# A change to a kernel

A Trainium2 kernel in raw Bass. Each change is traced through the code before it is run; then its result is given, and at the end why.

## The inputs

From the reference program:

~~~python
D_MODEL = 1024
BATCH = 1
SEQ = 512
DEPTH = 1
EPS = 1e-6
CONV_WIDTH = 4
N_BRANCHES = 3
GMLP_WIDTH = D_MODEL
GMLP_GROUPS = 8
GMLP_GROUP_DIM = GMLP_WIDTH // GMLP_GROUPS
GMLP_CHUNK = 128
LRU_WIDTH = D_MODEL
LRU_HEADS = 8
LRU_HEAD_DIM = LRU_WIDTH // LRU_HEADS
LRU_C = 8.0
SSD_WIDTH = D_MODEL
SSD_HEAD_DIM = 64
SSD_HEADS = SSD_WIDTH // SSD_HEAD_DIM
SSD_GROUPS = 4
SSD_HEADS_PER_GROUP = SSD_HEADS // SSD_GROUPS
SSD_STATE = 128
SSD_CHUNK = 128
SSD_CONV_DIM = SSD_WIDTH + 2 * SSD_GROUPS * SSD_STATE
MLP_HIDDEN = 4 * D_MODEL
GMLP_IN = 2 * GMLP_WIDTH
LRU_IN = 2 * LRU_WIDTH
SSD_IN = SSD_WIDTH + SSD_CONV_DIM + SSD_HEADS
GATE_IN = N_BRANCHES * D_MODEL
D_IN = GMLP_IN + LRU_IN + SSD_IN + GATE_IN
SPLIT_POINTS = (GMLP_IN,
                GMLP_IN + LRU_IN,
                GMLP_IN + LRU_IN + SSD_WIDTH,
                GMLP_IN + LRU_IN + SSD_WIDTH + SSD_CONV_DIM,
                GMLP_IN + LRU_IN + SSD_IN)
DEPTH_2 = 2
MEM_LEN = 256
D_FF = 2816
def setup_inputs(seed=0):
    out = dict(first_inputs(seed))
    for name, value in second_inputs(seed + 1).items():
        if name != "x":
            out[name + "_2"] = value
    return out
def setup_inputs(seed=0):
    import zlib
    import numpy as np
    out = dict(_drawn_inputs(seed))
    spreads = {}
    factors = {'lru_b_r': 5.982,
     'lru_b_i': 3.912,
     'ffn1_norm_2': 5.429,
     'mix_norm_2': 3.491,
     'conf_dw_b_2': 6.214,
     'conf_ln_g_2': 36.245,
     'conf_ln_b_2': 36.623,
     'xa_norm_2': 8.0,
     'mem_norm_2': 8.0,
     'ffn2_norm_2': 8.0,
     'final_norm_2': 32.283}
    for name, (base, spread) in spreads.items():
        noise = np.random.default_rng([zlib.crc32(name.encode()), seed]).standard_normal(out[name].shape)
        drawn = base * np.exp(spread * noise) if base else spread * noise
        out[name] = __import__('jax').numpy.asarray(drawn.astype(out[name].dtype))
    for name, factor in factors.items():
        out[name] = (out[name] * factor).astype(out[name].dtype)
    return out
~~~

## The kernel

This version passes the check below. Parts that the changes do not touch are left out, as marked.

~~~python
from contextlib import ExitStack
import numpy as np
import concourse.bass as bass
from concourse import mybir
P = 128
S = 512
D = 1024
KT = D // P
NB = S // P
MEM = 256
EPS = 1e-6
LN_EPS_2 = 1e-5
# ... lines 13 to 56 left out
P0, NPAIR, KTS = {}, {}, {}
_at = 0
for _name, _n, _k in PHASES:
    P0[_name], NPAIR[_name], KTS[_name] = _at, _n, _k
# ... lines 61 to 66 left out
BANK = {}
# ... lines 68 to 109 left out
        self.sem, self.name, self.n = sem, name, 0
# ... lines 111 to 114 left out
    def at(self, *key):
        return Signal.marks.get((self.name, key), 1)
HALF = S // 2
BLOCKED = [f"down{_p}" for _p in range(3)] + [f"{_f}d{_l}{_i}" for _l in range(2) for _f in ("f1", "f2") for _i in range(2)]
BEFORE_BLOCKED = {PHASES[_i][0]: PHASES[_i + 1][0] for _i in range(len(PHASES) - 1) if PHASES[_i + 1][0] in BLOCKED}
A11, S1, S2, A12, S3, S4, A22 = range(7)
FIRST, MIX1, MIX2, SECOND, MIX3, THIRD, MIX4 = range(7)
D12, D12O, D32, D14 = range(4)
# ... lines 123 to 126 left out
def build_program(nc, A, out):
    names = [n for n, _, _ in PHASES]
    last_pair = TOTAL - 1
    with ExitStack() as ctx:
        def sb(name, shape, dt=F32):
            return ctx.enter_context(nc.sbuf_tensor(name, shape, dt))
        def sem(name):
            return ctx.enter_context(nc.semaphore(name))
# ... lines 135 to 156 left out
        mix_shape = [P, KT // 2, 4, HALF]
# ... lines 158 to 161 left out
        def at(off, *shape):
            n = int(np.prod(shape))
            assert off + n <= size, (off, shape, size)
            v = arena[:, off:off + n]
            if len(shape) == 1:
                return v
            dims = "abcd"[:len(shape)]
            return v.rearrange(f"p ({' '.join(dims)}) -> p {' '.join(dims)}", **dict(zip(dims[:-1], shape[:-1])))
# ... lines 170 to 173 left out
        G = [ctx.enter_context(nc.psum_tensor(f"G{i}", [P, S], F32)) for i in range(4)]
        B = [ctx.enter_context(nc.psum_tensor(f"B{i}", [P, S], F32)) for i in range(4)] + G
        s_load = [sem("s_load0"), sem("s_load1")]
        s_whi, s_wlo = sem("s_weights_hi"), sem("s_weights_lo")
        s_mm, s_free = sem("s_panels_multiplied"), sem("s_pairs_evacuated")
# ... lines 179 to 202 left out
        block_p = signal("s_block_product")
        sum_v, op_a, op_v = signal("s_weight_block_sum"), signal("s_weight_block_hi"), signal("s_weight_block_lo")
        seed_a, gone_v = signal("s_bank_seeded"), signal("s_block_evacuated")
# ... lines 206 to 275 left out
        def source(name, i):
            nk = KTS[name]
# ... lines 278 to 375 left out
        def rope_tile(key):
            kind_, t = key
            return {"q": lambda: cut(qkv, t), "k": lambda: cut(qkv, 4 + t), "qi": lambda: cut(qi, t), "ki": lambda: ki}[kind_]()
        cross_steps = [(x, b) for x in range(4) for b in range(NB)]
        def query_bank(l, k):
            return G[2 * (P0[f"xo{l}"] % 2) + k]
        def kv_bank(l, k):
            return G[2 * (P0[f"xk{l}"] % 2) + k]
# ... lines 384 to 396 left out
        block_sums = {S1: (19, 16), S2: (14, 17), S4: (15, 15)}
# ... lines 398 to 405 left out
        def slot(w, j, nk):
            s_ = j % 4
            return w[:, s_ // 2, 4 * (s_ % 2):4 * (s_ % 2) + nk // 2, :]
        def mlp_mix(p):
            v = arena[:, (10 + 2 * (p % 2)) * T:(12 + 2 * (p % 2)) * T]
            return [v[:, x * HALF:(x + 1) * HALF] for x in range(4)]
        def ffn_mix(q):
            return [tmp(b)[:, x:x + HALF] for b in (1 - q, 5 - q) for x in (0, HALF)]
        def last_mix(name):
# ... lines 415 to 422 stand in the diff
            load_x(sp, 0)
            load_x(sp, 1)
            for name in names:
                def load(i, n, q, landed):
                    if not isinstance(n, int) or n >= 2:
                        sp.wait_ge(s_wlo, 2 * n - 2)
                    for (ks, cs), src in source(name, i):
                        sp.dma_start(raw[:, q, ks, cs], src).then_inc(s_load[q], 16)
                    if (name, i) == ("v", 0):
# ... lines 432 to 439 left out
        def ssd_pe(pe, take, turn, panel_of_gb):
            rows_in, rest_in = (0,), (1, 2, 3, 6, 7, 0)
            def row(hh):
                g, r = hh // 4, hh % 4
                bank = take(("row", g, r), (ssd_v, ("seg", g, r)), rows_in)
# ... lines 445 to 447 left out
            for g in range(4):
# ... lines 449 to 454 left out
                bank = take(("cb", g), (ssd_v, ("cb", g)), rest_in)
# ... lines 456 to 462 left out
                for o in range(2):
                    bank = take(("st", g, o), (ssd_v, ("st", g, o)), rest_in)
# ... lines 465 to 468 left out
                for r in range(4):
                    if r % 2 == 0:
                        bank = take(("y", g, r // 2), (ssd_v, ("y", g, r // 2)), rest_in)
# ... lines 472 to 479 left out
                    if r % 2:
                        if r == 1:
                            pe.wait_ge(ssd_v.sem, ssd_v.at("st", g, 1))
                        carried = take(("carried", g, r // 2), (ssd_v, ("carried", g, r // 2)),
# ... lines 484 to 488 left out
        def dsa_pe(pe, l, take, turn, half_kv, rotate, part_of_mixed):
            score_in, turned_in, sums_in, out_in = (2, 3), ((6, 7), (4, 5))[P0[f"xk{l}"] % 2], (0,), ((1,), (0,))
            def scores(s):
# ... lines 492 to 495 left out
                pair_banks = [take(("s", l, s + x), (dsa_v, ("s", l, s + x)), score_in) for x in range(2)]
# ... lines 497 to 501 left out
            def sums(step):
                bank = take(("cln", l, step), (conv_v, ("stat", l, step)), sums_in)
# ... lines 504 to 507 left out
                        pe.wait_ge(conv_p.sem, conv_p.at("add", l, adds["conf", CONV_TAPS - 1, k]))
# ... lines 509 to 514 left out
            for i in range(-3, len(steps)):
# ... lines 516 to 525 left out
                if i >= 0:
# ... lines 527 to 529 left out
                    if hh == 0:
                        obank = take(("o", l, b), (dsa_v, ("o", l, b)), out_in[b % 2])
# ... lines 532 to 548 left out
        def cross_pe(pe, l, take, turn, half_query, part_of_output):
# ... lines 550 to 552 left out
            def scores(s):
# ... lines 554 to 556 left out
                bank = take(("xs", l, s), (xa_a, ("exp", l, s)), score_in)
# ... lines 558 to 562 left out
            for i in range(-3, len(cross_steps)):
# ... lines 564 to 569 left out
                if i >= 0:
# ... lines 571 to 573 left out
                    for d in range(2):
                        if b == 0:
                            out_banks[d] = take(("xo", l, x, d), (xa_v, ("lo", l, 2 * x + d)), out_in)
# ... lines 577 to 590 left out
        def _(pe):
# ... lines 592 to 600 left out
            def take(key, until, among=None):
                if among:
                    b = among[banks.get(among, 0) % len(among)]
                    banks[among] = banks.get(among, 0) + 1
                else:
                    b = banks["next"] % banks["count"]
                    banks["next"] += 1
                if banks["until"][b] is not None:
                    s_, k_ = banks["until"][b]
                    pe.wait_ge(s_.sem, s_.at(*k_))
                banks["until"][b] = until
                BANK[key] = b
                return B[b]
            def turn(key, blocks, until, among=None):
                bank, m = take(key, until, among), None
                for o, src in enumerate(blocks):
                    m = pe.transpose(bank[0:src.shape[1], o * P:o * P + src.shape[0]], src,
                                     ident[0:src.shape[0], 0:src.shape[0]])
                m.then_inc(full.sem, full.mark(*key))
# ... lines 620 to 628 left out
            def tile_order(name, i):
                return tuple(range(KTS[name]))
            def pair(name, i, n, q, first, second, width, ready=None, after=None):
                if not isinstance(n, int) or n >= 2:
                    pe.wait_ge(s_free, n - 1)
                for k, (hi, lo) in enumerate((first, second)):
                    pe.wait_ge(s_wlo, 2 * n + (k + 1))
                    panel(k, G[2 * q + k], hi, lo, tile_order(name, i if isinstance(i, int) else 1), width, ready if isinstance(i, int) and i == 0 else None)\
# ... lines 637 to 645 left out
            def blocks(name):
                nk, (hi, lo) = KTS[name], inner_of(name)
                late = (P0[name] - 1) % 2
                def product(i, m, bank, tiles, start):
                    j, ins = 7 * i + m, None
                    w_h, w_l = slot(w_hi, j, nk), slot(w_lo, j, nk)
                    for p in tiles:
                        if i == 0 and m in (FIRST, SECOND, THIRD):
                            kt = 2 * p + (m != FIRST)
                            pe.wait_ge(s_yl, BASE[name][2] - (nk - 1 - kt))
                        elif i == 0:
                            pe.wait_ge(mix_lo_v.sem, mix_lo_v.at(name, p, {MIX1: D12, MIX2: D12O, MIX3: D32, MIX4: D14}[m]))
                        if m in (FIRST, SECOND, THIRD):
                            x0 = (2 * p + (m != FIRST)) * S + (HALF if m == THIRD else 0)
                            b_h, b_l = hi[:, x0:x0 + HALF], lo[:, x0:x0 + HALF]
                        else:
                            kind_ = {MIX1: D12, MIX2: D12O, MIX3: D32, MIX4: D14}[m]
                            b_h, b_l = m_hi[:, p, kind_, :], m_lo[:, p, kind_, :]
                        for t, (a, b) in enumerate(((w_h, b_h), (w_h, b_l), (w_l, b_h))):
                            ins = pe.matmul(bank[:, 0:HALF], a[:, p, :], b, start=start and p == 0 and t == 0,
                                            stop=p == nk // 2 - 1 and t == 2, skip_group_check=True)
                    if tiles[-1] == nk // 2 - 1 and m < MIX4:
                        ins.then_inc(block_p.sem, block_p.mark(name, i, m))
                    elif tiles[-1] == nk // 2 - 1:
# ... lines 670 to 687 stand in the diff
                    if i:
                        product(i, MIX2, x, every, False)
                        pe.wait_ge(op_v.sem, op_v.at(name, i, A12))
                        product(i, SECOND, y, every, False)
                    else:
                        product(i, MIX2, x, every[:-1], False)
                        pe.wait_ge(op_v.sem, op_v.at(name, i, A12))
                        product(i, SECOND, y, every[:-2], False)
                        product(i, MIX2, x, every[-1:], False)
                        product(i, SECOND, y, every[-2:], False)
                    pe.wait_ge(op_v.sem, op_v.at(name, i, S3))
                    pe.wait_ge(seed_a.sem, seed_a.at(name, i, "z"))
                    product(i, MIX3, z, every, False)
# ... lines 701 to 709 stand in the diff
                pe.matmul(bank[:, 0:n], ones, stat[:, 0:n], start=True, stop=True)\
                  .then_inc(full.sem, full.mark("norm", r))
            def by_tile(sig, key, panel_=0):
                def ready(k, kt):
                    if k == panel_:
                        pe.wait_ge(sig.sem, sig.at(*key, kt))
                return ready
            def sums_after_first(r):
                return lambda i, k: norm_pe(r) if (i, k) == (0, 0) else None
# ... lines 719 to 725 left out
            def turn_params(b):
                n = sum(c for _, c in BATCHES[b])
# ... lines 728 to 735 left out
            for kt in range(KT):
                pe.wait_ge(norm_v.sem, norm_v.at("lo", 0, kt))
                for t, (a, b) in enumerate(((w_hi, n_hi), (w_hi, n_lo), (w_lo, n_hi))):
                    m = pe.matmul(G[0][0:16, :], a[:, 1, kt, 0:16], b[:, kt * S:(kt + 1) * S],
                                  start=(kt == 0 and t == 0), stop=(kt == KT - 1 and t == 2))
            m.then_inc(s_mm, 2)
            def turn_x(i, k):
# ... lines 743 to 748 left out
                if (i, k) == (2, 1):
                    pe.wait_ge(ssd_v.sem, ssd_v.at("ends"))
                    bank = take(("ends",), (ssd_a, ("ends",)))
# ... lines 752 to 768 left out
            def mix(groups):
                pe.wait_ge(gmlp_v.sem, gmlp_v.at("normed", NB - 1))
                for g in groups:
                    bank = take(("mix", g), (gmlp_v, ("mixed", g)))
# ... lines 773 to 777 left out
            def lru_gates(jj):
# ... lines 779 to 781 left out
                for g in range(2):
                    bank = take(("ri", jj, g), (lru_a, ("ri", jj, g)))
# ... lines 784 to 794 left out
            def half_kv(l, x):
                name, i, k, n = kv_panel(l, x // 2)
                if x % 2 == 0:
                    if k == 0 and i + P0[name] > P0[f"xk{l}"]:
                        pe.wait_ge(kv_a.sem, kv_a.at("out", l, x // 2 - 2))
                    elif i + P0[name] > P0[f"xk{l}"]:
# ... lines 801 to 813 left out
            def half_query(l, x):
                i, k, n = x // 4, x % 4 // 2, P0[f"xq{l}"] + x // 4
                if x % 2 == 0:
                    if i == 0:
                        take(("query", l, k), (xa_v, ("q", l, 0)), (2 + k,))
                    elif i == 1:
                        pe.wait_ge(s_free, n - 1)
                    elif k == 0:
# ... lines 822 to 834 left out
            def part_of_mixed(l, k, tiles):
# ... lines 836 to 846 left out
                for kt in tiles:
                    if kt < 2:
                        pe.wait_ge(conv_v.sem, conv_v.at("lo", l, kt))
                    for t, (a, b) in enumerate(((w_hi, hi), (w_hi, lo), (w_lo, hi))):
                        m = pe.matmul(G[2 * (n % 2) + k][:, :], a[:, k, kt, :], b[:, kt * S:(kt + 1) * S],
# ... lines 852 to 870 left out
            def panel_of_gb(p):
# ... lines 872 to 880 left out
                panel(k, G[k], *(branch if k else normed), tile_order("gb", i), S).then_inc(s_mm, 1)
            pe.wait_ge(s_free, P0["gb"] - 1)
            ssd_pe(pe, take, turn, panel_of_gb)
            wide(False)
            def group_sums(g):
                bank = take(("zsum", g), (z_v, ("var", g)))
# ... lines 887 to 894 left out
            for p in range(4):
                gemm(f"up{p}", xn, ready=None if p else by_tile(norm_v, ("lo", 1)), after=None if p else sums_after_first(1))
                if p < 3:
                    blocks(f"down{p}")
                else:
                    gemm(f"down{p}", y, ready=y_ready(BASE[f"down{p}"][2], 8))
            def both_sums(i, k):
                if (i, k) == (0, 0):
                    norm_pe(2)
                    bank = take(("norm", 4), (norm_v, ("var", 4)))
# ... lines 905 to 919 left out
            def rotate(l, key, among=None):
                kind_, t = key
                pe.wait_ge(s_free, P0[{"qi": "qidx", "ki": "kidx"}.get(kind_, kind_) + str(l)] + t // 2 + 1)
                bank = take(("rot", l) + key, (rope_v, ("rot", l) + key), among)
                if kind_ == "ki":
                    twice = take(("twice", l), (rope_v, ("tile", l, "ki", 0)))
# ... lines 926 to 928 left out
                    pe.matmul(twice[:, :], twofold[:, 0, :], kw[0:64, :], start=True, stop=True)\
                      .then_inc(full.sem, full.mark("rot", l, *key))
                    return
                pe.matmul(bank[:, :], rot, rope_tile(key), start=True, stop=True)\
                  .then_inc(full.sem, full.mark("rot", l, *key))
            def values(l):
                hi, lo = normed_for(f"vv{l}")
                for i in range(2):
                    n = P0[f"vv{l}"] + i
                    pe.wait_ge(s_free, n - 1)
                    for k in range(2):
                        pe.wait_ge(s_wlo, 2 * n + k + 1)
                        for b in range(NB):
                            bank = G[2 * (n % 2) + b // 2][:, 256 * (b % 2):256 * (b % 2) + 256]
# ... lines 943 to 951 left out
            def between_panels(l, p):
                if p == 0:
                    norm_pe(5 + 5 * l)
                if p == 3:
                    pe.wait_ge(s_free, P0[f"kidx{l}"] + 1)
                    turn(("w_tok", l), [kw[:, t * P:(t + 1) * P] for t in range(NB)], (rope_v, ("w_tok", l)))
                    bank = take(("rstd_tok", l), (rope_v, ("rstd_tok", l)))
# ... lines 959 to 962 left out
                for key in rotations.get(p, ()):
                    rotate(l, key)
                if p in index_heads:
# ... lines 966 to 968 left out
                    for i in heads:
                        o = 64 * (i % 2)
                        bank = take(("idx", l, b, i), (dsa_a, ("idx", l, b, i)))
                        pe.matmul(bank[:, 0:w], cut(qi, i // 2)[o:o + 64, b * P:(b + 1) * P], ki[o:o + 64, 0:w],
                                  start=True, stop=True).then_inc(full.sem, full.mark("idx", l, b, i))
            for l in range(2):
                def ffn(f, r):
                    for part in range(3):
# ... lines 977 to 980 left out
                        if part < 2:
                            blocks(f"{f}d{l}{part}")
# ... lines 983 to 993 left out
                for kt in range(KT):
                    pe.wait_ge(norm_v.sem, norm_v.at("lo", r + 1, kt))
                    for t, (a, b) in enumerate(((w_hi, hi), (w_hi, lo), (w_lo, hi))):
                        m = pe.matmul(G[2 * (n % 2) + 1][0:INDEX, :], a[:, 1, kt, 0:INDEX], b[:, kt * S:(kt + 1) * S],
# ... lines 998 to 1063 left out
        def tap_product(act, l, kind_, t, k):
# ... lines 1065 to 1072 left out
            elif t == 0:
# ... lines 1074 to 1077 left out
                    act.wait_ge(conv_p.sem, conv_p.at("add", l, a - 4))
                ins = act.activation(tap_buffers[a % 4], src, ACT.Copy, scale=w)
            ins.then_inc(conv_a.sem, conv_a.mark("product", l, kind_, t, k))
# ... lines 1081 to 1083 left out
        def dsa_act(act, l, prep, product):
            mixed_, _ = inner_of(f"mwo{l}")
            def kv_out(p):
                name, i, k, n = kv_panel(l, p)
                if p == 8:
                    act.wait_ge(conv_a.sem, conv_a.at("product", l, *products[-1]))
                dst = cut(xk if name[1] == "k" else xvt, 2 * i + k, MEM)
                ins = act.activation(dst, kv_bank(l, k)[:, 0:MEM], ACT.Copy)
# ... lines 1092 to 1099 left out
            for i in range(-2, len(steps)):
# ... lines 1101 to 1112 left out
                if p is not None and i < 30:
                    name, _, k, n = kv_panel(l, p)
# ... lines 1115 to 1123 left out
                if p is not None:
                    if i == 30:
                        name, _, k, n = kv_panel(l, p)
# ... lines 1127 to 1187 left out
        def _(act):
# ... lines 1189 to 1193 left out
            def prep(n, q, landed, k):
# ... lines 1195 to 1202 left out
                elif isinstance(n, int):
# ... lines 1204 to 1206 left out
            def product(n, k):
                act.wait_ge(s_mm, 2 * n + (k + 1))
            def evacuate(name, store, unroll=False):
                def body(i, n, q, landed):
                    for k in range(2):
                        prep(n, q, landed, k)
                        if k == 0 and (not isinstance(n, int) or n >= 1):
                            act.wait_ge(s_free, n)
                        product(n, k)
                        ins = store(i, k, G[2 * q + k])
                        if k == 1:
                            ins.then_inc(s_free, 1)
                loop_pairs(act, name, body, unroll=unroll)
            def squared_relu(name, r=None):
                def body(i, n, q, landed):
# ... lines 1222 to 1230 left out
                    if last:
# ... lines 1232 to 1235 left out
                        operand_hi(down, 0, S2)
                        operand_hi(down, 0, A12)
                        seed(down, 0, "y")
# ... lines 1239 to 1250 left out
                    if down:
                        for kind_ in (D12, D12O, D32, D14):
                            mix_hi(down, i, kind_, mlp_mix(i))
                loop_pairs(act, name, body, peel=0 if r is None else 2, unroll=name in BEFORE_BLOCKED)
            def swiglu(name, r=None, more=None):
                def body(i, n, q, landed):
                    down = BEFORE_BLOCKED.get(name)
                    last = down and i == NPAIR[name] - 1
                    if last:
# ... lines 1260 to 1264 left out
                        operand_hi(down, 0, S2)
                        operand_hi(down, 0, A12)
                        seed(down, 0, "y")
# ... lines 1268 to 1277 left out
                    elif r is not None and isinstance(i, int) and i == 0:
# ... lines 1279 to 1284 left out
                    if down and i % 2:
                        for kind_ in (D12, D12O, D32, D14):
# ... lines 1287 to 1290 left out
            def operand_hi(name, i, m):
                n, nk, j = P0[name] + i, KTS[name], 7 * i + m
                if m == A11:
                    act.wait_ge(s_load[n % 2], LANDED[n])
                elif m in (S1, S2, S3, S4):
                    act.wait_ge(sum_v.sem, sum_v.at(name, i, m))
                if i == 0 and m < A12:
                    act.wait_ge(s_mm, 2 * n - (m != S2))
                elif m == A12:
                    act.wait_ge(s_mm, 2 * n)
                else:
                    act.wait_ge(block_p.sem, block_p.at(name, *((i, m - 4) if m > A12 else (i - 1, m + 3))))
# ... lines 1303 to 1307 left out
            def next_half_hi(name, x):
# ... lines 1309 to 1311 left out
                if x < 3:
                    act.wait_ge(block_p.sem, block_p.at(name, 3, SECOND + x))
                else:
                    act.wait_ge(s_mm, 2 * n)
                ins = act.activation(w_hi[:, k, half, :], raw[:, n % 2, half, k * P:(k + 1) * P], ACT.Copy)
                if x % 2:
                    ins.then_inc(s_whi, 1)
                else:
                    ins.then_inc(op_a.sem, op_a.mark(name, "next", k))
            def mix_hi(name, p, kind_, values):
# ... lines 1322 to 1334 stand in the diff
                    if i:
                        operand_hi(name, i, A12)
                        seed(name, i, "y")
                    operand_hi(name, i, S3)
                    if i:
                        operand_hi(name, i, S4)
                    seed(name, i, "z")
                    if i == 0:
                        operand_hi(name, i, S4)
# ... lines 1344 to 1349 stand in the diff
                            next_half_hi(name, x)
                next_half_hi(name, 3)
            def only_prep(name, more=None):
                def body(i, n, q, landed):
                    for k in range(2):
                        prep(n, q, landed, k)
                        if more:
                            more(i, k, n)
                loop_pairs(act, name, body, unroll=bool(more))
# ... lines 1359 to 1423 left out
            for i in range(4):
                n = P0["v"] + i
                for k in range(2):
# ... lines 1427 to 1430 left out
                    ins = act.activation(cut(vt, 2 * i + k), G[2 * (n % 2) + k][:, :], ACT.Gelu_apprx_tanh)
# ... lines 1432 to 1449 left out
            for i in range(4):
                n = P0["u"] + i
                for k in range(2):
# ... lines 1453 to 1456 left out
                    ins = act.activation(cut(u, 2 * i + k), G[2 * (n % 2) + k][:, :], ACT.Gelu_apprx_tanh)
# ... lines 1458 to 1473 left out
            def lru_inputs(j):
# ... lines 1475 to 1480 left out
                act.activation(xpad[j % 2][:, 3:3 + S], G[2 * q][:, :], ACT.Copy).then_inc(lru_a.sem, lru_a.mark("x", j))
# ... lines 1482 to 1487 left out
                act.activation(lt[2 + j % 2], G[2 * q + 1][:, :], ACT.Gelu_apprx_tanh).then_inc(s_free, 1)
# ... lines 1489 to 1503 left out
            def gate_a(i):
# ... lines 1505 to 1509 left out
                act.activation(tmp(i % 2), G[2 * q][:, :], ACT.Sigmoid, bias=col("b_gate", i)).then_inc(s_ao, 1)
# ... lines 1511 to 1529 left out
            for i in range(NPAIR["xbc"]):
                n = P0["xbc"] + i
                q = n % 2
                for k in range(2):
# ... lines 1534 to 1539 left out
                    ins = act.activation(cpad[j % 4][:, 3:3 + S], G[2 * q + k][:, :], ACT.Copy)
# ... lines 1541 to 1549 left out
            def after_panel_of_gb(p):
# ... lines 1551 to 1553 left out
                if k == 0:
# ... lines 1555 to 1557 left out
                    act.activation(tmp(5), G[0][:, :], ACT.Tanh, bias=half_bias[:, i:i + 1], scale=0.5).then_inc(s_ao, 1)
# ... lines 1559 to 1573 left out
            for i in range(NPAIR["z"]):
                n = P0["z"] + i
                q = n % 2
                for k in range(2):
# ... lines 1578 to 1583 left out
                    elif k == 0:
                        act.wait_ge(ssd_v.sem, ssd_v.at("out", 3, 1))
                    ins = act.activation(tmp(2 + k), G[2 * q + k][:, :], ACT.Silu)
# ... lines 1587 to 1595 left out
            for i in range(NPAIR["cgate"]):
                n = P0["cgate"] + i
                q = n % 2
                for k in range(2):
# ... lines 1600 to 1603 left out
                    ins = act.activation(cut(c_gate, 2 * i + k), G[2 * q + k][:, :], ACT.Sigmoid,
# ... lines 1605 to 1622 left out
            for p in range(4):
                squared_relu(f"up{p}", None if p else 1)
                if p < 3:
                    blocks(f"down{p}")
# ... lines 1627 to 1638 left out
            for l in range(2):
# ... lines 1640 to 1653 left out
                for p, (name, i, k) in enumerate(mix):
# ... lines 1655 to 1666 left out
                    if name in ("qidx", "q", "k"):
# ... lines 1668 to 1670 left out
                        dst = cut(qi if name == "qidx" else qkv, 2 * i + k + (4 if name == "k" else 0))
# ... lines 1672 to 1792 left out
        def rope(dve, link, l, key, part):
            x = rope_tile(key)
            dve.wait_ge(full.sem, full.at("rot", l, *key))
            dve.tensor_tensor(part, B[BANK.get(("rot", l) + key, 0)][:, :], sincos_r[:, 1, :], ALU.mult)\
               .then_inc(rope_v.sem, rope_v.mark("rot", l, *key))
            plain = B[BANK.get(("twice", l), 0)][:, :] if key[0] == "ki" else x
            link(dve.tensor_tensor(x, plain, sincos_r[:, 0, :], ALU.mult))
            dve.tensor_tensor(x, x, part, ALU.add).then_inc(rope_v.sem, rope_v.mark("tile", l, *key))
            dve.wait_ge(rope_v.sem, rope_v.at("tile", l, *key))
# ... lines 1802 to 1829 left out
        def dsa_dve(dve, link, l, lo_of, prep_lo):
# ... lines 1831 to 1869 left out
            for i in range(-3, len(steps)):
# ... lines 1871 to 1881 left out
                if p is not None:
                    name, _, k, n = kv_panel(l, p)
# ... lines 1884 to 1930 left out
        def _(dve):
# ... lines 1932 to 1936 left out
            def chained(name, body, per_pair, unroll, peel=0, extra=0):
                base = count["n"]
                def wrapped(i, n, q, landed):
                    first = isinstance(i, int) and i == 0
                    count["n"] = 0
                    count["more"] = i * per_pair + (base if first else base + extra)
                    body(i, n, q, landed)
                    assert count["n"] == per_pair + (extra if first else 0)
                loop_pairs(dve, name, wrapped, unroll=unroll, peel=peel)
                count["n"], count["more"] = base + per_pair * NPAIR[name] + extra, 0
            def prep_lo(n, q, k):
# ... lines 1948 to 1955 left out
                elif isinstance(n, int):
# ... lines 1957 to 1961 left out
            def only_prep(name, extra=None):
                def body(i, n, q, landed):
                    for k in range(2):
                        prep_lo(n, q, k)
                        if extra:
                            extra(2 * i + k)
                loop_pairs(dve, name, body, unroll=bool(extra) or P0[name] < 2)
            def product(n, k):
                dve.wait_ge(s_mm, 2 * n + (k + 1))
            def lo_of(dst, value, hi):
                return dve.tensor_tensor(dst, value, hi.bitcast(F32), ALU.subtract)
            def operand_sum(name, i, m):
                n, nk = P0[name] + i, KTS[name]
                a, b = {S1: (quarter(n, 0, 1, nk), quarter(n, 1, 1, nk)), S3: (quarter(n, 0, 1, nk), quarter(n, 0, 0, nk)),
                        S2: (quarter(n, 0, 0, nk), operand(n, S1, nk)), S4: (quarter(n, 1, 0, nk), operand(n, S2, nk))}[m]
                if m == S1:
                    dve.wait_ge(s_load[n % 2], LANDED[n])
                elif m == S2:
                    dve.wait_ge(sum_v.sem, sum_v.at(name, i, S1))
                elif m == S4:
                    dve.wait_ge(sum_v.sem, sum_v.at(name, i, S2))
                dve.tensor_tensor(operand(n, m, nk), a, b, ALU.add).then_inc(sum_v.sem, sum_v.mark(name, i, m))
            def operand_lo(name, i, m):
                n, nk, j = P0[name] + i, KTS[name], 7 * i + m
# ... lines 1986 to 2004 left out
            def mix_value(name, p, kind_, values, even, odd):
                e1, e2, o1, o2 = even[:, 0:HALF], even[:, HALF:S], odd[:, 0:HALF], odd[:, HALF:S]
                if kind_ == D12:
                    ins = dve.tensor_tensor(values[kind_], e1, e2, ALU.subtract)
                elif kind_ == D32:
# ... lines 2010 to 2015 left out
            def mix_lo(name, p, kind_, values):
                dve.wait_ge(mix_a.sem, mix_a.at(name, p, kind_))
                lo_of(m_lo[:, p, kind_, :], values[kind_], m_hi[:, p, kind_, :]).then_inc(mix_lo_v.sem, mix_lo_v.mark(name, p, kind_))
            def blocks(name, scale):
                def evacuate(i, bank, panel_, tokens, sign, after):
                    dst = cut(h, 2 * i + panel_)[:, tokens * HALF:(tokens + 1) * HALF]
                    if after:
                        dve.wait_ge(gone_v.sem, gone_v.at(name, i, after))
                    return dve.scalar_tensor_tensor(dst, bank[:, 0:HALF], sign * scale, dst, ALU.mult, ALU.add)
                def next_sum(name, i, m):
                    if i < 3:
                        operand_sum(name, i + 1, m)
                def next_lo(name, i, x):
                    if i < 3:
                        operand_lo(name, i + 1, (A11, S1, S2)[x])
                    else:
                        next_half_lo(name, x)
                def evacuate_y(i, y):
                    dve.wait_ge(block_p.sem, block_p.at(name, i, SECOND))
# ... lines 2035 to 2043 stand in the diff
                        operand_sum(name, i, S4)
                    operand_lo(name, i, S3)
                    dve.wait_ge(block_p.sem, block_p.at(name, i, MIX1))
                    evacuate(i, extra, 0, 1, 1.0, None).then_inc(gone_v.sem, gone_v.mark(name, i, "q12"))
                    if i == 0:
                        mix_value(name, KTS[name] // 2 - 1, D14, last_mix(name), *last_tiles(name))
                    operand_lo(name, i, S4)
                    if i:
                        next_sum(name, i, S1)
                    evacuate(i, extra, 1, 1, -1.0, None).then_inc(gone_v.sem, gone_v.mark(name, i, "q22"))
# ... lines 2054 to 2068 stand in the diff
                    next_lo(name, i, 2)
                last_of(3)
                next_half_lo(name, 3)
            def first_operands(name, at_):
                if at_ == -1:
                    for m in (S1, S3, S2, S4):
                        operand_sum(name, 0, m)
                if at_ == 0:
                    operand_lo(name, 0, A11)
# ... lines 2078 to 2081 left out
                if at_ == 2:
                    operand_lo(name, 0, S2)
# ... lines 2084 to 2088 left out
            def residual(name, scale=1.0, more=None):
                def body(i, n, q, landed):
                    for k in range(2):
# ... lines 2092 to 2094 left out
                        ins = dve.scalar_tensor_tensor(cut(h, 2 * i + k), G[2 * q + k][:, :], scale, cut(h, 2 * i + k),
# ... lines 2096 to 2102 left out
            def follow(name, scale, r, gain=None, g0=0, more_of=None):
                def body(i, n, q, landed):
                    for k in range(2):
# ... lines 2106 to 2109 left out
                        ins = dve.scalar_tensor_tensor(cut(h, j), G[2 * q + k][:, :], scale, cut(h, j), ALU.mult, ALU.add)
# ... lines 2111 to 2137 left out
            def norm_rstd(r, n=S, dst=rstd):
                dve.wait_ge(norm_a.sem, norm_a.at("std", r))
                link(dve.reciprocal(dst[:, 0:n], stat[:, 0:n]))
            def squared_relu(name, r=None):
                def body(i, n, q, landed):
# ... lines 2143 to 2160 left out
                    for k in range(2):
                        product(n, k)
                        dve.scalar_tensor_tensor(tmp(2 * q + k), G[2 * q + k][:, :], 0.0, rstd[:, :], ALU.max, ALU.mult)\
# ... lines 2164 to 2169 left out
                        if last and k == 0:
# ... lines 2171 to 2174 left out
                            mix_lo(down, i, D12, mlp_mix(i))
                            first_operands(down, 1)
                        elif last:
                            first_operands(down, 2)
                    squares(ins)
                    if last:
# ... lines 2181 to 2183 left out
                        mix_lo(down, i, D12O, mlp_mix(i))
                        low(1)
                        mix_lo(down, i, D32, mlp_mix(i))
# ... lines 2187 to 2191 left out
                    if down:
                        for kind_ in (D12, D12O, D32, D14):
                            mix_value(down, i, kind_, mlp_mix(i), tmp(4), tmp(5))
                        for kind_ in (D12, D12O, D32, D14):
                            mix_lo(down, i, kind_, mlp_mix(i))
# ... lines 2197 to 2200 left out
                chained(name, body, 1, name in BEFORE_BLOCKED, peel=0 if r is None else 2, extra=0 if r is None else 1)
            def swiglu(name, r=None, more=None):
                def body(i, n, q, landed):
# ... lines 2204 to 2210 left out
                    if last:
# ... lines 2212 to 2214 left out
                        mix_lo(down, i // 2, D12, values)
                        dve.wait_ge(s_free, n)
                        product(n, 0)
                        dve.tensor_tensor(tmp(q), G[2 * q][:, :], rstd[:, :], ALU.mult).then_inc(s_ao, 1)
                        first_operands(down, 1)
                        product(n, 1)
                        dve.tensor_tensor(tmp(4 + q), G[2 * q + 1][:, :], rstd[:, :], ALU.mult).then_inc(s_free, 1)
# ... lines 2222 to 2229 left out
                        mix_lo(down, i // 2, D12O, values)
                        dve.wait_ge(s_yh, 2 * i + (BASE[name][1] + 2))
                        lo_of(cut(inner_of(name)[1], i), odd, cut(inner_of(name)[0], i)).then_inc(s_yl, 1)
                        mix_lo(down, i // 2, D32, values)
# ... lines 2234 to 2239 left out
                    elif first:
# ... lines 2241 to 2244 left out
                    dve.tensor_tensor(tmp(q), G[2 * q][:, :], rstd[:, :], ALU.mult).then_inc(s_ao, 1)
# ... lines 2246 to 2248 left out
                    dve.tensor_tensor(tmp(4 + q), G[2 * q + 1][:, :], rstd[:, :], ALU.mult).then_inc(s_free, 1)
# ... lines 2250 to 2257 left out
                    if down and i % 2:
                        for kind_ in (D12, D12O, D32, D14):
                            mix_value(down, i // 2, kind_, ffn_mix(q), tmp(3 - q), tmp(2 + q))
                        for kind_ in (D12, D12O, D32, D14):
                            mix_lo(down, i // 2, kind_, ffn_mix(q))
# ... lines 2263 to 2297 left out
            def log1p_square(dst, e, a, b):
                link(dve.tensor_tensor(a, e, b, ALU.mult))
                link(dve.tensor_tensor(b, a, a, ALU.mult))
                link(dve.tensor_scalar(dst, b, 1.0 / 17, None, ALU.mult))
            def log1p_terms(dst, b, first, last):
                for d in range(first, last - 1, -2):
                    link(dve.scalar_tensor_tensor(dst, dst, 1.0 / d, b, ALU.add, ALU.mult))
            def log1p(dst, e, a, b):
                log1p_ratio(e, a, b)
                log1p_square(dst, e, a, b)
                log1p_terms(dst, b, 15, 3)
                link(dve.scalar_tensor_tensor(dst, dst, 1.0, a, ALU.add, ALU.mult))
# ... lines 2310 to 2320 left out
            def params_out(b):
                n = sum(c for _, c in BATCHES[b])
# ... lines 2323 to 2350 left out
            dve.tensor_scalar(z, G[0][0:16, :], small[0:16, 176:177], None, ALU.add).then_inc(s_free, 1)
# ... lines 2352 to 2490 left out
            for name, i in SLOTS:
# ... lines 2492 to 2508 left out
                else:
# ... lines 2510 to 2512 left out
                    dve.tensor_tensor(cut(merged, i), G[2 * q + 1][:, :], tmp(i % 2), ALU.mult).then_inc(s_free, 1)
# ... lines 2514 to 2651 left out
            for l in range(2):
# ... lines 2653 to 2672 left out
                for p, (name, i, k) in enumerate(mix):
# ... lines 2674 to 2689 left out
                    if name == "conv":
# ... lines 2691 to 2693 left out
                        dst = (av[k][:, 30:30 + S], tmp(4 + k), bg[k], hc[k][:, 2:2 + S], tmp(2 + k))[i]
# ... lines 2695 to 2771 left out
        def _(pool):
# ... lines 2773 to 2776 left out
            for dst, src in ((g_bc, A["gmlp_ln_g"]), (b_bc, A["gmlp_ln_b"]),
                             (bs_bc, A["gmlp_b_s"].rearrange("o g t -> o (g t)"))):
                pool.dma_start(dst, src.to_broadcast([P, D])).then_inc(s_gb, 16)
# ... lines 2780 to 2798 left out
                    pool.wait_ge(conv_a.sem, conv_a.at("product", l, kind_, t, k))
                    if t > 1:
                        pool.wait_ge(conv_p.sem, conv_p.at("add", l, adds[kind_, t - 1, k]))
# ... lines 2802 to 2804 left out
                    ins.then_inc(conv_p.sem, conv_p.mark("add", l, a))
                    if (kind_, t, k) == ("short", 2, 1):
                        for x in range(2):
                            pool.wait_ge(conv_p.sem, conv_p.at("add", l, adds["short", 2, x]))
# ... lines 2809 to 2847 left out
~~~

## The check

Each version is built for the chip and then run in the instruction-level simulator with its race detector on. The run must end, and the outputs must be finite and agree with the reference within bounds. A version can fail by a data race, a semaphore race, a deadlock, NaN or inf, wrong values, a read of memory that it has not written, or a refusal by the build. The simulator fills memory that was never written with NaN and refuses most reads of bytes that still belong to an earlier tile. The race detector takes semaphore waits and drains, with what follows from them, as order. Queue order serves between TensorE's matmuls and transposes, except in the row-tile case below; on another engine it does not order a compute instruction's write after an earlier compute instruction's read, whatever the distance. It also counts as data races, when nothing orders them, two engines on one PSUM bank and 32-partition quadrant, reads included; two matmuls from different row tiles of one tiling mode into one bank and quadrant; and two Pool instructions in which different Q7 cores both read or both write the same 16 partitions, the cores being counted from each operand's start partition. A wait on an engine's compute instruction covers its earlier compute instructions. Most reads of SBUF or PSUM bytes last written under another tensor's name are refused, padding included.

## Change 1, to the kernel above

~~~diff
--- before.py
+++ after.py
@@ -415,8 +415,8 @@
             return mlp_mix(3) if name[0] == "d" else ffn_mix((P0[name] - 1) % 2)
         def accumulators(name, i):
             late = (P0[name] - 1) % 2
-            x = G[2 * (1 - late) + 1] if i % 2 == 0 else B[BANK.get(("blocks", name, i), 0)]
-            return x, G[2 * late], G[2 * late + 1], G[2 * (1 - late)]
+            x, extra = (B[BANK.get((key, name, i), 0)] for key in ("blocks", "extra"))
+            return x, G[2 * (1 - late)], G[2 * late], G[2 * late + 1], extra
         block = ctx.enter_context(nc.Block())
         @block.sync
         def _(sp):
@@ -670,18 +670,12 @@
                         ins.then_inc(s_mm, 2)
                 for i in range(4):
                     n, every = P0[name] + i, range(nk // 2)
-                    if i == 0:
-                        pe.wait_ge(s_free, n - 1)
-                    if i % 2:
-                        take(("blocks", name, i), (gone_v, (name, i, "x")))
-                    elif i:
-                        pe.wait_ge(gone_v.sem, gone_v.at(name, i - 2, "x"))
-                    x, y, z, extra = accumulators(name, i)
+                    take(("blocks", name, i), (gone_v, (name, i, "x")))
+                    take(("extra", name, i), (gone_v, (name, i, "q22")))
+                    x, y, z, w, extra = accumulators(name, i)
                     pe.wait_ge(op_v.sem, op_v.at(name, i, A11))
                     product(i, FIRST, x, every, True)
                     pe.wait_ge(op_v.sem, op_v.at(name, i, S1))
-                    if i:
-                        pe.wait_ge(gone_v.sem, gone_v.at(name, i - 1, "q22"))
                     product(i, MIX1, extra, every, True)
                     pe.wait_ge(op_v.sem, op_v.at(name, i, S2))
                     pe.wait_ge(seed_a.sem, seed_a.at(name, i, "y"))
@@ -701,9 +695,9 @@
                     pe.wait_ge(op_v.sem, op_v.at(name, i, S4))
                     product(i, THIRD, x, every, False)
                     pe.wait_ge(s_wlo, 2 * n + 2)
-                    pe.wait_ge(gone_v.sem, gone_v.at(name, i, "z"))
-                    product(i, MIX4, z, every, False)
-                pe.wait_ge(gone_v.sem, gone_v.at(name, 3, "q22"))
+                    pe.wait_ge(seed_a.sem, seed_a.at(name, i, "w"))
+                    product(i, MIX4, w, every, False)
+                pe.wait_ge(gone_v.sem, gone_v.at(name, 3, "y"))
             def norm_pe(r, n=S, among=None):
                 bank = take(("norm", r), (norm_v, ("var", r)), among)
                 pe.wait_ge(norm_v.sem, norm_v.at("summed", r, KT - 1))
@@ -1322,13 +1316,14 @@
                 act.wait_ge(mix_v.sem, mix_v.at(name, p, kind_))
                 act.activation(m_hi[:, p, kind_, :], values[kind_], ACT.Copy).then_inc(mix_a.sem, mix_a.mark(name, p, kind_))
             def seed(name, i, which):
-                x, y, z, _ = accumulators(name, i)
-                act.wait_ge(block_p.sem, block_p.at(name, i, FIRST if which == "y" else MIX2))
-                if which == "y" and i:
-                    act.wait_ge(gone_v.sem, gone_v.at(name, i - 1, "y"))
+                x, y, z, w, _ = accumulators(name, i)
+                act.wait_ge(block_p.sem, block_p.at(name, i, {"y": FIRST, "z": MIX2, "w": MIX3}[which]))
+                if which == "w" or i == 0:
+                    act.wait_ge(s_free, P0[name] + i - (which == "y"))
                 else:
-                    act.wait_ge(s_free, P0[name] + i)
-                act.activation((y if which == "y" else z)[:, 0:HALF], x[:, 0:HALF], ACT.Copy)\
+                    act.wait_ge(gone_v.sem, gone_v.at(name, i - 1, which))
+                dst, value = {"y": (y, x), "z": (z, x), "w": (w, z)}[which]
+                act.activation(dst[:, 0:HALF], value[:, 0:HALF], ACT.Copy)\
                    .then_inc(seed_a.sem, seed_a.mark(name, i, which))
             def blocks(name):
                 for i in range(4):
@@ -1344,6 +1339,8 @@
                         mix_hi(name, KTS[name] // 2 - 1, D14, last_mix(name))
                     operand_hi(name, i, A22)
                     for x in range(3):
+                        if x == 1:
+                            seed(name, i, "w")
                         if i < 3:
                             operand_hi(name, i + 1, (A11, S1, S2)[x])
                         else:
@@ -2035,9 +2032,9 @@
                     evacuate(i, y, 0, 0, 1.0, None).then_inc(gone_v.sem, gone_v.mark(name, i, "y"))
                 def last_of(i):
                     dve.wait_ge(s_mm, 2 * (P0[name] + i) + 2)
-                    evacuate(i, accumulators(name, i)[2], 1, 0, -1.0, None).then_inc(s_free, 1)
+                    evacuate(i, accumulators(name, i)[3], 1, 0, -1.0, None).then_inc(s_free, 1)
                 for i in range(4):
-                    x, y, z, extra = accumulators(name, i)
+                    x, y, z, _, extra = accumulators(name, i)
                     if i:
                         last_of(i - 1)
                         operand_lo(name, i, A12)
@@ -2054,15 +2051,13 @@
                     operand_lo(name, i, A22)
                     if i:
                         next_sum(name, i, S3)
-                        evacuate_y(i, y)
-                        next_lo(name, i, 0)
-                    dve.wait_ge(block_p.sem, block_p.at(name, i, MIX3))
+                    else:
+                        mix_lo(name, KTS[name] // 2 - 1, D14, last_mix(name))
+                    evacuate_y(i, y)
+                    next_lo(name, i, 0)
+                    next_sum(name, i, S2)
+                    dve.wait_ge(seed_a.sem, seed_a.at(name, i, "w"))
                     evacuate(i, z, 1, 1, -1.0, "q22").then_inc(gone_v.sem, gone_v.mark(name, i, "z"))
-                    if i == 0:
-                        mix_lo(name, KTS[name] // 2 - 1, D14, last_mix(name))
-                        next_lo(name, i, 0)
-                        evacuate_y(i, y)
-                    next_sum(name, i, S2)
                     next_lo(name, i, 1)
                     dve.wait_ge(block_p.sem, block_p.at(name, i, THIRD))
                     evacuate(i, x, 0, 1, 1.0, "q12").then_inc(gone_v.sem, gone_v.mark(name, i, "x"))
~~~

### Trace

1. The diff, hunk by hunk.
   - `accumulators`: `x` and a new `extra` come from `B[BANK.get((key, name, i), 0)]`. `y` becomes `G[2 * (1 - late)]`, `z` `G[2 * late]`, and a new `w` is `G[2 * late + 1]`.
   - PE head of the `blocks` loop: two `take` calls per block (until gone "x" and gone "q22"). Removed: the `s_free` wait at i=0, the gone "x" wait of i-2, and the gone "q22" wait of i-1.
   - PE tail: MIX4 goes into `w` after seed "w"; the final wait is gone (3,"y").
   - ACT `seed`: third kind "w", copied from `z`, with new waits.
   - ACT `blocks`: `seed(name, i, "w")` at x == 1.
   - DVE `last_of` reads `w`; the unpacking gains an entry.
   - DVE tail: `mix_lo` D14, `evacuate_y`, `next_lo` 0 and `next_sum` S2 all precede the `z` evacuation, which waits on seed "w".

2. Arithmetic. `y` starts as `x` after FIRST, then takes SECOND. `z` starts as `x` after MIX2, then takes MIX3. Formerly `z` was evacuated with sign -1 to panel 1 tokens 1, then took MIX4 and was evacuated with -1 to panel 1 tokens 0. Now `w` is a copy of `z` after MIX3 plus MIX4, evacuated by `evacuate(i, accumulators(name, i)[3], 1, 0, -1.0, None)`. Index 3 of `(x, y, z, w, extra)` is `w`. Same sums; the unpackings all have five places.

3. Do the seeded banks accumulate? By the Trainium skill's PSUM page, a ScalarE write leaves `has_written` alone, and a matmul without `first_mm` adds only where the bit is set. Take P0 even: late = 1, `y` = G0, `z` = G2, `w` = G3. Pair P0-1 of the phase before wrote G2 and G3, pair P0-2 wrote G0 and G1, in the up phases as full panels whose bits stay set. Inside `blocks`, only FIRST and MIX1 pass `start` True, and they go to `x` and `extra` in B. No start reaches G0, G2 or G3, so the bits last through i=3. This rests on `take` drawing from B0..B3; the setting of `banks["count"]` is left out, though the old odd-block `take` needed the same while G2 and G3 were live. The B banks begin each block with a start. Closed on the printed lines.

4. Bank rotation. With a count of 4 and a first slot b: i=0 has b, b+1; i=1 has b+2, b+3; i=2 has b, b+1 again. At i=2 the takes wait for gone (0,"x") and gone (0,"q22"); at i=3 for those of i=1. Both marks are produced on DVE: "q22" by `evacuate(i, extra, 1, 1, -1.0, None)`, "x" at the end of the block. DVE reads `extra` for "q12" before "q22", and a wait covers earlier instructions. ACT also reads `x` in seeds "y" and "z"; PE waited seed "z" before MIX3, well before two blocks later. The removed "q22" wait of i-1 guarded the single shared `extra`, which no longer exists.

5. First block, G side. Seed "y" at i=0 waits `s_free` >= P0-1: pairs 0..P0-2 evacuated, exactly the last user of G[2*(1-late)]. Seeds "z" and "w" wait `s_free` >= P0, covering pair P0-1. FIRST and MIX1 no longer touch G, so the removed PE wait `s_free, n - 1` protects nothing in PSUM; the operands have their own `op_v`, `s_yl` and `mix_lo_v` waits.

6. Does ACT code after the early seed "y" rely on the stronger old wait (P0)? In `squared_relu` and `swiglu` the following ACT lines (1239 to 1250, 1268 to 1277) are left out. `swiglu` on DVE signals its first product by `s_ao` and its second by `s_free`; whether ACT reads the second without a wait of its own cannot be seen. This stays an open risk, not a finding.

7. Middle block, i=1, seeds. "y": FIRST(1) and gone (0,"y"), so DVE has read G0 and SECOND(0) is behind that. "z": MIX2(1) and gone (0,"z"). "w": MIX3(1) and `s_free` >= P0+1, which `last_of(0)` gives after reading `w`. PE waits seed "y" before MIX2 writes `x`, and seed "z" before MIX3, hence before THIRD writes `x`. PE does not write `z` after MIX3. Seed "w" reads `z`, and DVE reads `z` only after `dve.wait_ge(seed_a.sem, seed_a.at(name, i, "w"))`. ACT and DVE therefore never share that bank, and MIX3 is ordered through ACT's own wait. MIX4 waits the seed before writing `w`.

8. Is there a cycle? ACT in block i: seed "z", A22, A11 of i+1 (waits SECOND), seed "w" (waits MIX3 and `last_of(i-1)`), S1 (MIX3), S2 (THIRD). DVE: `last_of(i-1)` first, later `operand_lo` A22, `evacuate_y` (SECOND), `next_lo` 0 (the hi part of A11, which ACT issues before seed "w"), `next_sum` S2, then the seed "w" wait. PE: MIX3 needs seed "z" and the S3 low; THIRD needs the S4 low; MIX4 needs seed "w" and the A22 low, which DVE issues before waiting on seed "w". No arrow returns. At i=0, DVE's `mix_lo` D14 waits `mix_hi` D14, which ACT issues after seed "z", needing only MIX2 and the s_free count. At i=3, `next_half_hi` 0 waits SECOND(3), again before seed "w". Closed.

9. Moved DVE work. Is `next_sum` S2 too early without the MIX3 wait? It reads raw quarters and the S1 sum, with the wait on S1 in `operand_sum`. `block_sums` gives S2 the tiles 14 and 17; their selection is left out, but two entries fit pair parity, so the old contents are S2 of i-1, already consumed. At i=0 it still follows `mix_lo` D14 of `last_mix`. `next_lo` 1 rewrites the slot of j = 7i+8, last used by j = 7i+4 (MIX3's S3); seed "w" implies MIX3. `next_lo` 0 reuses 7i+3, SECOND's slot, and `evacuate_y` waits for SECOND.

10. Evacuation into `h`. `z` still waits "q22" and `x` "q12" on the same halves. `y` and `w` write distinct halves. ACT's seeds do not touch `h`.

11. Exit. The next phase's pair n' = P0+4 has the parity of P0, so it writes G[2*(1-late)] and its neighbour. It waits `s_free` >= P0+3 and the closing gone (3,"y"), the last read of `y`; the neighbour had no block user. Pair P0+5 writes the old `z` and `w` after `s_free` >= P0+4, which `last_of(3)` raises after all earlier DVE reads. The `x` and `extra` banks of i=2 and i=3 remain guarded by `banks["until"]`, so dropping the final "q22" wait opens nothing. `BANK` defaults to 0 and the marks default to 1, which fits a build that first collects them; the old `x` for odd blocks used the same table.

12. Legality. Seed "w" is a ScalarE copy of fp32 PSUM to fp32 PSUM, 256 columns, different banks. No new SBUF space and no new PSUM tensor is used.

13. Weighing. No fault follows from the printed lines. The riskiest new access is the pair of reads of `z`, by ACT for seed "w" and by DVE for the evacuation; the DVE wait on `seed_a` at "w" closes it. What remains is the weaker seed "y" wait beside left-out ACT lines. The forecast is that the version passes.

Verdict before the run: it passes the check (chance of passing: 84 in 100).

### Result

The version passed the check. It also gave the right result on a Trainium2 chip.

## Why change 1 passed

A near version failed with a data race:

~~~text
PsumBankConflict: PSUM bank conflict (core 0): DVE READ(G0) and the earlier Activation READ(G0) both use PSUM bank 0, partitions 0-31, and nothing orders them: the earlier instruction is Activation instruction #416 and engine DVE is only synchronized with Activation instructions through #415.
Prior Instruction I-20411 : ACT Activation wait:S[s_pairs_evacuated]>=61 out=[dt.float32@G1_set:[[512, 128], [1, 256]]] in=[dt.float32@G0_set:[[512, 128], [1, 256]], 0, 1, 0] func=ActivationFunctionType.Copy  update:S[s_bank_seeded]++1
[cut]
~~~

From that version to this one:

~~~diff
--- before.py
+++ after.py
@@ -2057,5 +2057,5 @@
                     next_lo(name, i, 0)
                     next_sum(name, i, S2)
-                    dve.wait_ge(block_p.sem, block_p.at(name, i, MIX3))
+                    dve.wait_ge(seed_a.sem, seed_a.at(name, i, "w"))
                     evacuate(i, z, 1, 1, -1.0, "q22").then_inc(gone_v.sem, gone_v.mark(name, i, "z"))
                     next_lo(name, i, 1)
~~~

The easiest break is on bank `z`. Before the change only DVE read it. Now ACT copies it into `w` in `seed(name, i, "w")`, and DVE evacuates it too. Both only need MIX3 finished, so a wait on MIX3 alone lets the two reads overlap. `dve.wait_ge(seed_a.sem, seed_a.at(name, i, "w"))` prevents this: the increment sits on the ACT copy itself, and that copy has already waited for MIX3, so DVE still reads the finished product.

The near version waited on `block_p.at(name, i, MIX3)` instead. Its message pairs a DVE read of G0 with an ACT copy from G0 to G1, I-20411, which increments `s_bank_seeded`. G0 and G1 are `z` and `w` when `late` is 0. DVE was synchronized with ACT only through #415, and the copy is #416. Instruction #415 is likely the ACT operand copy just before the seed, on which `next_lo(name, i, 0)` waits.

The deciding rule, two engines on one PSUM bank and 32-partition quadrant with reads included, is in the message. The Trainium skill's PSUM page states it as well and reports ScalarE-read with VectorE-read colliding on trn2. The near version on a chip: not run.

The trace in hindsight. The forecast was right. Step 7 decided it: ACT's seed "w" reads `z`, and DVE reads `z` only after the wait on that seed. Step 13 names the same access and the same line as the riskiest. Step 8 shows that the wait closes no cycle.

Step 3 rested on a left-out `banks["count"]`, step 9 on a left-out tile choice, and step 6 left open ACT lines after the weaker seed "y" wait. The pass shows no fault from these in the simulator; the chip's right result is one observation and proves no ordering.

To carry over. When a change makes a second engine read a PSUM bank that another engine evacuates, check that one read waits on the other read's completion and not merely on the matmul that both follow.
